# Moving the last output-projection unit to another PSUM pair, with its PE and DVE waits rewritten

A Trainium2 kernel in raw Bass, reviewed for correctness before it was run.

## The reference

~~~python
import math
import jax, jax.numpy as jnp
from jax import lax
import numpy as np
D_MODEL = 1024
BATCH = 1
SEQ = 512
DEPTH = 1
DIFF_HEADS = 4
DIFF_QK_DIM = 64
DIFF_V_DIM = 2 * DIFF_QK_DIM
DIFF_WIDTH = DIFF_HEADS * DIFF_V_DIM
MOBA_HEADS = 8
MOBA_HEAD_DIM = 64
MOBA_WIDTH = MOBA_HEADS * MOBA_HEAD_DIM
MOBA_BLOCK = 256
MOBA_TOPK = 3
MOBA_Q_CHUNK = 16
MIX_WIDTH = DIFF_WIDTH + MOBA_WIDTH
IN_WIDTH = 4 * DIFF_WIDTH + 4 * MOBA_WIDTH
N_BUCKETS = 32
MAX_DISTANCE = 128
N_BIAS_HEADS = DIFF_HEADS + MOBA_HEADS
Q_BLOCK = 128
NORM_EPS = 1e-6
SUBLN_EPS = 1e-5
NEG = -1e30
kernel_name = "hymba_diff_moba_hybrid"
def rmsnorm(x, g, eps=NORM_EPS):
    xf = x.astype(jnp.float32)
    ms = jnp.mean(xf * xf, axis=-1, keepdims=True)
    return (xf * lax.rsqrt(ms + eps) * g.astype(jnp.float32)).astype(x.dtype)
def rel_bucket(dist):
    n = jnp.maximum(dist, 0)
    max_exact = N_BUCKETS // 2
    nf = jnp.maximum(n, 1).astype(jnp.float32)
    large = max_exact + (jnp.log(nf / max_exact) / math.log(MAX_DISTANCE / max_exact)
                         * (N_BUCKETS - max_exact)).astype(jnp.int32)
    large = jnp.minimum(large, N_BUCKETS - 1)
    return jnp.where(n < max_exact, n, large)
def diff_attention(q, k, v, lam, lambda_init, subln_g, bias_tab):
    B, H, S = q.shape[0], q.shape[1], q.shape[2]
    scale = DIFF_QK_DIM ** -0.5
    nqb = S // Q_BLOCK
    q_blocks = jnp.moveaxis(q.reshape(B, H, nqb, Q_BLOCK, 2, DIFF_QK_DIM), 2, 0)
    k_pos = jnp.arange(S)
    def one_block(args):
        qb, blk = args
        q_pos = blk * Q_BLOCK + jnp.arange(Q_BLOCK)
        dist = q_pos[:, None] - k_pos[None, :]
        bias = jnp.moveaxis(bias_tab[rel_bucket(dist)], -1, 0)
        logits = jnp.einsum('bhqcd,bhkcd->bhcqk', qb, k).astype(jnp.float32) * scale
        logits = logits + bias[None, :, None].astype(jnp.float32)
        logits = jnp.where(dist >= 0, logits, -jnp.inf)
        p = jax.nn.softmax(logits, axis=-1)
        w = p[:, :, 0] - lam * p[:, :, 1]
        return jnp.einsum('bhqk,bhkd->bhqd', w.astype(v.dtype), v)
    out = lax.map(one_block, (q_blocks, jnp.arange(nqb)))
    out = jnp.moveaxis(out, 0, 2).reshape(B, H, S, DIFF_V_DIM)
    return rmsnorm(out, subln_g, SUBLN_EPS) * (1.0 - lambda_init)
def moba_attention(q, k, v, bias_tab):
    B, H, S, D = q.shape
    scale = D ** -0.5
    nb = -(-S // MOBA_BLOCK)
    pad = nb * MOBA_BLOCK - S
    kp = jnp.pad(k, ((0, 0), (0, 0), (0, pad), (0, 0)))
    vp = jnp.pad(v, ((0, 0), (0, 0), (0, pad), (0, 0)))
    kb = kp.reshape(B, H, nb, MOBA_BLOCK, D)
    vb = vp.reshape(B, H, nb, MOBA_BLOCK, D)
    k_mean = jnp.mean(kb.astype(jnp.float32), axis=3)
    top = max(1, min(MOBA_TOPK, nb - 1))
    bias_flat = bias_tab.T.reshape(-1)
    head_off = (jnp.arange(H) * N_BUCKETS)[None, :, None, None, None]
    nc = S // MOBA_Q_CHUNK
    q_chunks = jnp.moveaxis(q.reshape(B, H, nc, MOBA_Q_CHUNK, D), 2, 0)
    gather_blocks = jax.vmap(jax.vmap(lambda blocks, idx: blocks[idx]))
    blk_off = jnp.arange(MOBA_BLOCK)
    def one_chunk(args):
        qb, ci = args
        t0 = ci * MOBA_Q_CHUNK
        q_pos = t0 + jnp.arange(MOBA_Q_CHUNK)
        cur = t0 // MOBA_BLOCK
        gate = jnp.einsum('bhqd,bhnd->bhqn', qb.astype(jnp.float32), k_mean)
        gate = jnp.where(jnp.arange(nb) < cur, gate, NEG)
        _, idx = lax.top_k(gate, top)
        valid = idx < cur
        k_sel = gather_blocks(kb, idx)
        v_sel = gather_blocks(vb, idx)
        k_sel_pos = idx[..., None] * MOBA_BLOCK + blk_off
        s_sel = jnp.einsum('bhqd,bhqtkd->bhqtk', qb, k_sel).astype(jnp.float32) * scale
        dist_sel = q_pos[:, None, None] - k_sel_pos
        s_sel = s_sel + bias_flat[head_off + rel_bucket(dist_sel)].astype(jnp.float32)
        s_sel = jnp.where(valid[..., None], s_sel, -jnp.inf)
        s_sel = s_sel.reshape(B, H, MOBA_Q_CHUNK, top * MOBA_BLOCK)
        k_own = lax.dynamic_slice_in_dim(kb, cur, 1, axis=2)[:, :, 0]
        v_own = lax.dynamic_slice_in_dim(vb, cur, 1, axis=2)[:, :, 0]
        dist_own = q_pos[:, None] - (cur * MOBA_BLOCK + blk_off)[None, :]
        bias_own = jnp.moveaxis(bias_tab[rel_bucket(dist_own)], -1, 0)
        s_own = jnp.einsum('bhqd,bhkd->bhqk', qb, k_own).astype(jnp.float32) * scale
        s_own = s_own + bias_own[None].astype(jnp.float32)
        s_own = jnp.where(dist_own >= 0, s_own, -jnp.inf)
        p = jax.nn.softmax(jnp.concatenate([s_sel, s_own], axis=-1), axis=-1)
        p_sel = p[..., :top * MOBA_BLOCK].reshape(B, H, MOBA_Q_CHUNK, top, MOBA_BLOCK)
        p_own = p[..., top * MOBA_BLOCK:]
        return (jnp.einsum('bhqtk,bhqtkd->bhqd', p_sel.astype(v.dtype), v_sel)
                + jnp.einsum('bhqk,bhkd->bhqd', p_own.astype(v.dtype), v_own))
    out = lax.map(one_chunk, (q_chunks, jnp.arange(nc)))
    return jnp.moveaxis(out, 0, 2).reshape(B, H, S, D)
def setup_inputs(seed: int = 0) -> dict:
    key = jax.random.key(seed)
    ks = jax.random.split(key, 8)
    x = jax.random.normal(ks[0], (BATCH, SEQ, D_MODEL), jnp.float32)
    norm_pre_g = 1.0 + 0.02 * jax.random.normal(ks[1], (DEPTH, D_MODEL), jnp.float32)
    w_in = jax.random.normal(ks[2], (DEPTH, D_MODEL, IN_WIDTH), jnp.float32) * D_MODEL ** -0.5
    diff_lambda = 0.1 * jax.random.normal(ks[3], (DEPTH, 4, DIFF_QK_DIM), jnp.float32)
    diff_subln_g = 1.0 + 0.02 * jax.random.normal(ks[4], (DEPTH, DIFF_V_DIM), jnp.float32)
    w_out = jax.random.normal(ks[5], (DEPTH, MIX_WIDTH, D_MODEL), jnp.float32) * MIX_WIDTH ** -0.5
    norm_post_g = 1.0 + 0.02 * jax.random.normal(ks[6], (DEPTH, D_MODEL), jnp.float32)
    rel_bias = 0.2 * jax.random.normal(ks[7], (N_BUCKETS, N_BIAS_HEADS), jnp.float32)
    return {"x": x, "norm_pre_g": norm_pre_g, "w_in": w_in, "diff_lambda": diff_lambda,
            "diff_subln_g": diff_subln_g, "w_out": w_out, "norm_post_g": norm_post_g,
            "rel_bias": rel_bias}
def reference(x, norm_pre_g, w_in, diff_lambda, diff_subln_g, w_out, norm_post_g, rel_bias):
    B, S, _ = x.shape
    splits = [DIFF_WIDTH, 2 * DIFF_WIDTH, 3 * DIFF_WIDTH, 4 * DIFF_WIDTH,
              4 * DIFF_WIDTH + MOBA_WIDTH, 4 * DIFF_WIDTH + 2 * MOBA_WIDTH,
              4 * DIFF_WIDTH + 3 * MOBA_WIDTH]
    bias_diff = rel_bias[:, :DIFF_HEADS]
    bias_moba = rel_bias[:, DIFF_HEADS:]
    for layer in range(DEPTH):
        h = rmsnorm(x, norm_pre_g[layer])
        u = jnp.einsum('bsd,de->bse', h, w_in[layer])
        dq, dk, dv, dg, mq, mk, mv, mg = jnp.split(u, splits, axis=-1)
        lambda_init = 0.8 - 0.6 * math.exp(-0.3 * layer)
        lp = diff_lambda[layer].astype(jnp.float32)
        lam = jnp.exp(jnp.sum(lp[0] * lp[1])) - jnp.exp(jnp.sum(lp[2] * lp[3])) + lambda_init
        to_qk = lambda t: jnp.transpose(t.reshape(B, S, DIFF_HEADS, 2, DIFF_QK_DIM), (0, 2, 1, 3, 4))
        dvh = jnp.transpose(dv.reshape(B, S, DIFF_HEADS, DIFF_V_DIM), (0, 2, 1, 3))
        a_out = diff_attention(to_qk(dq), to_qk(dk), dvh, lam, lambda_init,
                               diff_subln_g[layer], bias_diff)
        a_out = jnp.transpose(a_out, (0, 2, 1, 3)).reshape(B, S, DIFF_WIDTH) * jax.nn.silu(dg)
        to_h = lambda t: jnp.transpose(t.reshape(B, S, MOBA_HEADS, MOBA_HEAD_DIM), (0, 2, 1, 3))
        b_out = moba_attention(to_h(mq), to_h(mk), to_h(mv), bias_moba)
        b_out = jnp.transpose(b_out, (0, 2, 1, 3)).reshape(B, S, MOBA_WIDTH) * jax.nn.silu(mg)
        y = jnp.einsum('bse,ed->bsd', jnp.concatenate([a_out, b_out], axis=-1), w_out[layer])
        x = x + rmsnorm(y, norm_post_g[layer])
    return x
_drawn_inputs = setup_inputs
def setup_inputs(seed=0):
    import zlib
    import numpy as np
    out = dict(_drawn_inputs(seed))
    spreads = {}
    factors = {'diff_lambda': 8.0, 'diff_subln_g': 4.119, 'norm_post_g': 3.88}
    for name, (base, spread) in spreads.items():
        noise = np.random.default_rng([zlib.crc32(name.encode()), seed]).standard_normal(out[name].shape)
        drawn = base * np.exp(spread * noise) if base else spread * noise
        out[name] = __import__('jax').numpy.asarray(drawn.astype(out[name].dtype))
    for name, factor in factors.items():
        out[name] = (out[name] * factor).astype(out[name].dtype)
    return out
~~~

## The kernel before

This version failed with a data race:

~~~text
PsumBankConflict: PSUM bank conflict (core 0): DVE READ(unit_ps) and the earlier PE WRITE(unit_ps) both use PSUM bank 1, partitions 0-31, and nothing orders them: the earlier instruction is PE instruction #1671 and engine DVE is only synchronized with PE instructions through #1651. Two engines may not access one 2048-byte PSUM bank within the same 32-partition quadrant at the same time, reads included and whether or not their bytes overlap (here partitions 0-127 on PE and 0-127 on DVE): the bank is one single-ported RAM per partition and the hardware does not arbitrate. On trn2 the NEFF runs to completion and NRT reports TRAINIUM_NC_ERROR_TYPE_PSUM_COLLISION (NRT_EXEC_COMPLETED_WITH_ERR, code 1004), a colliding read can return corrupted data and a colliding Activation or DVE write is mostly dropped; measured for every pairing of a PE write, an Activation read or write and a DVE read or write in one block, clean across quadrants and across banks. Order the two with a semaphore wait, or put them on different banks. (neuron-cc's scheduler fences such pairs, in a pass concourse does not run; Tile serializes the accesses to each PSUM bank.)
Prior Instruction I-2585 :  PE Matmult out=[dt.float32@unit_ps_set+768:[[1024, 128], [1, 256]]] in=[dt.float16@w_lo_set+3328:[[12288, 128], [1, 256]], dt.float16@q_hi_set+768:[[4096, 128], [1, 128]]] start_tensor_calc=False stop_tensor_calc=False tile_size=(128, 128) tile_position=(0, 0) 
[cut]
~~~

Parts that the change does not touch are left out, as marked.

~~~python
import math
from contextlib import ExitStack
import concourse.bass as bass
from concourse import mybir
def bass_hymba_diff_moba_layer(
    nc: bass.Bass,
    x: bass.AP,
    norm_pre_g: bass.AP,
    w_in: bass.AP,
    diff_lambda: bass.AP,
    diff_subln_g: bass.AP,
    w_out: bass.AP,
    norm_post_g: bass.AP,
    rel_bias: bass.AP,
    out: bass.AP,
):
    fp32 = mybir.dt.float32
    fp16 = mybir.dt.float16
    ALU = mybir.AluOpType
    ACT = mybir.ActivationFunctionType
    P = 128
    SEQ, DM = x.shape[1], x.shape[2]
    TILES = SEQ // P
    KT = DM // P
    WIDTH = SEQ
    DH = 64
    CHUNKS = WIDTH // P
    DIFF_HEADS = 4
    HEADS = rel_bias.shape[1]
    BUCKETS = rel_bias.shape[0]
    MAX_DISTANCE = 128
    NORM_EPS, SUBLN_EPS = 1e-6, 1e-5
    LAMBDA_INIT = 0.8 - 0.6 * math.exp(-0.3 * 0)
    MASKED = -3e38
    W_SCALE = 64.0
    Q_SCALE = DH ** -0.5 / W_SCALE
    U_SCALE = 1.0 / W_SCALE
    ROOT_MEAN = DM ** -0.5
    GATE_SCALE = 2.0 * W_SCALE
    D = WIDTH
    GROUPS = [("v", 0, 2 * D), ("q", 0, 0), ("k", 0, D), ("v", 1, 6 * D), ("q", 1, 4 * D), ("k", 1, 5 * D),
              ("g", 1, 7 * D), ("g", 0, 3 * D)]
    IN_UNITS = len(GROUPS) * TILES
    Y_UNITS = 2 * TILES
    UNITS = IN_UNITS + Y_UNITS
    QUARTERS = 4 * (len(GROUPS) + 2)
    DOWN = list(range(TILES - 1, -1, -1))
# ... lines 48 to 54 left out
    UNIT = {unit_of(u)[:3]: u for u in range(UNITS)}
    STEPS = [(r, t, c) for r in range(2) for t in DOWN for c in range(CHUNKS)]
    NSTEP = len(STEPS)
    SLOTS = NSTEP + 2
    HALF = NSTEP // 2
    FIRST_UNITS = 3 * TILES
    shares = [(2, 1)] * HALF + [(2, 2)] * (HALF // 2) + [(1, 1)] * (HALF // 2) + [(2, 2), (0, 2)]
    quarters = iter((u, q) for u in range(FIRST_UNITS, UNITS) for q in range(4))
    FILL = [tuple([next(quarters) for _ in range(n)] for n in share) for share in shares]
    FILL_END = [[u for part in FILL[j] for u, q in part if q == 3] for j in range(SLOTS)]
    WARM_UP = (8, 2, 8)
    XRES_SLOT = NSTEP - 7
    FILL_LAST = list(quarters)
    LAST_UNITS = [u for u, q in FILL_LAST if q == 3]
    HALF_COLS = WIDTH // 2
    POOL_SPLITS = [1, 3]
    SPLIT_AHEAD = 4
    SPLIT_AT_UNIT = [[u + SPLIT_AHEAD] if u < 2 * TILES else [2 * u - SPLIT_AHEAD, 2 * u - SPLIT_AHEAD + 1]
                     for u in range(FIRST_UNITS)]
    SPLIT_SLOTS = [j for j in range(6 * TILES) if j not in (4, 6, 10, 14)]
    SPLIT_IN_SLOT = [[5 * TILES + n for n, slot in enumerate(SPLIT_SLOTS) if slot == j] for j in range(SLOTS)]
    AT_HALF = {HALF + 4 * (i + 1) + 2 + half: (DOWN[i], half) for i in range(TILES - 1) for half in range(2)}
    AT_ORDER = [(t, half) for t in DOWN for half in range(2)]
    def at_bank(t, half):
        return ((2 * TILES - 1 - t) + (half if t == 0 else 0)) % 2
    TWICE_SLOT = {4 * m - 3: m for m in range(1, 2 * TILES)}
    K_UNITS = [u for u in range(IN_UNITS) if unit_of(u)[0] == "k"]
    POST_SLOT = {STEPS[i][:2]: i + 2 for i in range(NSTEP) if i % 4 == 3}
    PT_ORDER_X = [("x", 0, 0), ("x", 0, 1), ("x", 2, 0)]
    SCORE_USES_X = 2
    PT_ORDER = list(PT_ORDER_X)
# ... lines 86 to 88 left out
    PT_USE = {k: n for n, k in enumerate(PT_ORDER)}
    X_USES = len(PT_ORDER_X)
    X_PARTS = [2] + [1] * (TILES - 1)
# ... lines 92 to 99 left out
    ROW = SEQ + P
    bias_rows = nc.dram_tensor("bias_rows", (HEADS, ROW), fp32, kind="Internal")
# ... lines 102 to 110 left out
    with ctx:
        def sb(name, shape, dt=fp32):
            return ctx.enter_context(nc.sbuf_tensor(name, shape, dt))
        def sem(name):
            return ctx.enter_context(nc.semaphore(name))
# ... lines 116 to 171 left out
        unit_ps = ctx.enter_context(nc.psum_tensor("unit_ps", [P, 2, 512], fp32))
        score_ps = ctx.enter_context(nc.psum_tensor("score_ps", [P, 2, 512], fp32))
        pt_ps = ctx.enter_context(nc.psum_tensor("pt_ps", [P, 2, 512], fp32))
        o_ps = ctx.enter_context(nc.psum_tensor("o_ps", [P, 2, 512], fp32))
# ... lines 176 to 247 left out
        def _(sp):
# ... lines 249 to 304 left out
            sp.wait_ge(g_turned, 1)
            sp.dma_start(g_row[:, :], norm_post_g[0].partition_broadcast(P)).then_inc(gpost_loaded, 16)
            for u in range(1, FIRST_UNITS):
                for n in SPLIT_AT_UNIT[u]:
# ... lines 309 to 326 left out
            for i, t in enumerate(DOWN[:-1]):
                sp.wait_ge(y_ready, i + 1)
                sp.dma_start(out_v[t], y_sb[:, t % 2, :]).then_inc(stored[t % 2], 16)
            for half in range(2):
                cols = slice(half * WIDTH, (half + 1) * WIDTH)
                sp.wait_ge(y_ready, TILES + half)
                sp.dma_start(out_v[0][:, cols], y_sb[:, 0, cols]).then_inc(stored_last, 16)
            sp.wait_ge(stored[0], 16)
            sp.wait_ge(stored[1], 16 * 2)
            sp.wait_ge(stored_last, 16 * 2)
        @block.gpsimd
        def _(pool):
# ... lines 339 to 344 left out
            def split_hi_part(n):
# ... lines 346 to 349 left out
                for half in range(2):
                    last = nc.gpsimd.tensor_scalar(w_hi[:, g % 3, k + half, :], src[:, half, :],
                                                   g_cols[:, k + half:k + half + 1], 1.0, ALU.mult, ALU.mult)
                last.then_inc(pool_split_hi, 1)
            for t in range(TILES):
                pool.wait_ge(x_squared, t + 1)
# ... lines 356 to 359 left out
                else:
                    nc.gpsimd.tensor_scalar(x_ms[:, t:t + 1], x_sq[:, t:t + 1], NORM_EPS, 1.0,
                                            ALU.add, ALU.mult).then_inc(x_mean, 1)
                pool.wait_ge(x_mean, t + 1)
                nc.gpsimd.tensor_tensor(x_rstd[:, t:t + 1], x_ms[:, t:t + 1], minus_half[:, 0:1],
# ... lines 365 to 369 left out
            for b in range(BUCKETS):
                lo = first_distance(b)
                hi = first_distance(b + 1) if b + 1 < BUCKETS else SEQ + 1
                last = nc.gpsimd.tensor_copy(row_sb[:, P - 1 + lo:P - 1 + hi],
                                             rel_t[:, b:b + 1].to_broadcast([HEADS, hi - lo]))
                if b == BUCKETS - 1:
                    last.then_inc(row_built, 1)
            pool.wait_ge(small_loaded, 32)
            keep = (1.0 - LAMBDA_INIT) ** 2
            for i, t in enumerate(DOWN):
                pool.wait_ge(sub_squared, DIFF_HEADS * (i + 1))
                nc.gpsimd.tensor_scalar(sub_ms[:, t, :], sub_sq[:, t, :], 1.0 / (2 * DH * keep),
                                        SUBLN_EPS / keep, ALU.mult, ALU.add).then_inc(sub_mean, 1)
                pool.wait_ge(sub_mean, i + 1)
                nc.gpsimd.tensor_tensor(sub_rstd[:, t, :], sub_ms[:, t, :], minus_half[:, :],
# ... lines 385 to 387 left out
                nc.gpsimd.tensor_tensor(rows, rows, sub_rstd[:, t, :].unsqueeze(2).to_broadcast([P, DIFF_HEADS, P]),
                                        ALU.mult).then_inc(sub_scaled, 1)
                pool.wait_ge(sub_scaled, i + 1)
                nc.gpsimd.tensor_tensor(rows, rows, subln[:, :].unsqueeze(1).to_broadcast([P, DIFF_HEADS, P]),
                                        ALU.mult).then_inc(diff_normed, 1)
            for i, t in enumerate(DOWN):
                pool.wait_ge(y_squared, 2 * i + 1)
                nc.gpsimd.tensor_scalar(y_part[:, t:t + 1], y_sq[:, t, 0:1], NORM_EPS * W_SCALE ** 2, 1.0,
                                        ALU.add, ALU.mult).then_inc(y_part_ready, 1)
                pool.wait_ge(y_part_ready, i + 1)
                pool.wait_ge(y_squared, 2 * (i + 1))
                nc.gpsimd.tensor_tensor(y_ms[:, t:t + 1], y_sq[:, t, 1:2], y_part[:, t:t + 1],
                                        ALU.add).then_inc(y_mean, 1)
                pool.wait_ge(y_mean, i + 1)
                if t == 0:
                    pool.wait_ge(y_squared, 2 * TILES + 1)
                    nc.gpsimd.tensor_tensor(y_last_ms[:, :], y_last_sq[:, :], y_ms[:, 0:1],
                                            ALU.add).then_inc(y_mean, 1)
# ... lines 406 to 409 left out
                nc.gpsimd.tensor_tensor(y_rstd[:, t:t + 1], y_ms[:, t:t + 1], minus_half[:, 0:1],
                                        ALU.pow).then_inc(y_rstd_ready, 1)
        @block.tensor
        def _(pe):
            def x_transposes(t, part=0):
                pe.wait_ge(xs_ready, x_count(t, part))
                if t >= 2:
                    pe.wait_ge(ht_ready, x_count(t - 2, X_PARTS[t - 2] - 1))
                n = KT // X_PARTS[t]
                for k in range(part * n, (part + 1) * n):
                    last = nc.tensor.transpose(xt_banks[t % 2][:, k // 4, (k % 4) * P:(k % 4 + 1) * P],
                                               x_sb[:, t, k * P:(k + 1) * P], ident[:, :])
                last.then_inc(pt_ready if t % 2 == 0 else score_ready, 1)
            def warm_up(n):
                for _ in range(n):
                    nc.tensor.matmul(unit_ps[:, 1, 0:P], ident[:, :], ident[:, :], start=True, stop=True)
            def unit_quarter(u, q):
                kind, half, i, g = unit_of(u)
                bank = unit_ps[:, u % 2, :]
                if q == 0:
                    if u >= IN_UNITS + 2:
                        pe.wait_ge(y_weighted, u - 1 - IN_UNITS)
                    elif u >= 2:
                        pe.wait_ge(unit_freed, u - 1)
                    if kind == "y":
                        pe.wait_ge(at_ready, 2 * (TILES - i))
                    else:
                        pe.wait_ge(ht_ready, x_count(i if kind in "vg" else TILES - 1))
                if (u, q) == (0, 2):
                    pe.wait_ge(ht_ready, 2)
                pe.wait_ge(split_lo, 4 * g + q + 1)
                for k in (2 * q, 2 * q + 1):
                    wh, wl = w_hi[:, g % 3, k, :], w_lo[:, g % 3, k, :]
                    if kind in "qk":
                        cols = slice(i * P, (i + 1) * P)
                        terms = [(wh[:, cols], ht[:, 0, k, :]), (wh[:, cols], ht[:, 1, k, :]),
                                 (wl[:, cols], ht[:, 0, k, :])]
                    elif kind == "y":
                        ah, al = at_hi[:, i % 2, k, :], at_lo[:, i % 2, k, :]
                        terms = [(ah, wh), (ah, wl), (al, wh)]
                    else:
                        rows = slice(i * P, (i + 1) * P)
                        hh, hl = ht[:, 0, k, rows], ht[:, 1, k, rows]
                        terms = [(hh, wh), (hh, wl), (hl, wh)]
                    for n, (a, b) in enumerate(terms):
                        last = nc.tensor.matmul(bank, a, b, start=(k == 0 and n == 0),
                                                stop=(k == KT - 1 and n == 2))
                if q == 3:
                    last.then_inc(unit_done, 1)
            def last_unit():
                _, _, i, g = unit_of(UNITS - 1)
                pe.wait_ge(y_weighted, UNITS - 2 - IN_UNITS)
                pe.wait_ge(at_ready, 2 * TILES)
                pe.wait_ge(split_lo, 4 * (g + 1))
                for half in range(2):
                    cols = slice(half * HALF_COLS, (half + 1) * HALF_COLS)
                    for k in range(KT):
                        wh, wl = w_hi[:, g % 3, k, cols], w_lo[:, g % 3, k, cols]
                        ah, al = at_hi[:, i % 2, k, :], at_lo[:, i % 2, k, :]
                        for n, (a, b) in enumerate(((ah, wh), (ah, wl), (al, wh))):
                            last = nc.tensor.matmul(unit_ps[:, (UNITS - 1) % 2, cols], a, b,
                                                    start=(k == 0 and n == 0), stop=(k == KT - 1 and n == 2))
                    last.then_inc(last_half_done, 1)
            def scores(i):
                r, t, c = STEPS[i]
                ch, n = r * CHUNKS + c, (t + 1) * P
                pe.wait_ge(q_doubled, 64 * (i // 4 + 1))
                pe.wait_ge(unit_freed, UNIT["q", r, c] + 1)
                pe.wait_ge(k_paired, 64 * (K_UNITS.index(UNIT["k", r, c]) + 1))
                if i >= 1:
                    pe.wait_ge(logits_ready, 2 * i)
                rows = slice(t * P, (t + 1) * P)
                for m in range(2):
                    nc.tensor.matmul(score_ps[:, m, 0:n], q_twice[:, (i // 4) % 2, m, c, :],
                                     k_pair[:, m, ch, 0:n], start=True, stop=False)
                for m in range(2):
                    part = slice(m * DH, (m + 1) * DH)
                    last = nc.tensor.matmul(score_ps[:, m, 0:n], q_lo[part, ch, rows],
                                            k_pair[part, m, ch, 0:n], start=False, stop=True)
                last.then_inc(score_ready, 1)
            def p_transposes(i):
                r, t, c = STEPS[i]
                if r == 0:
                    pe.wait_ge(combined, i + 1)
                else:
                    pe.wait_ge(exp_done, 2 * (i + 1))
                if pt_use("p", i):
                    pe.wait_ge(pt_freed, pt_use("p", i))
                for m in range(1 + r):
                    for k in range(t + 1):
                        cols = slice(k * P, (k + 1) * P)
                        last = nc.tensor.transpose(pt_ps[:, m, cols], probs[:, i % 2, m, cols], ident[:, :])
                last.then_inc(pt_ready, 1)
            def values(i):
                r, t, c = STEPS[i]
                o = i // 4
                if i % 4 == 0 and o >= 2:
                    pe.wait_ge(o_freed, o - 1)
                pe.wait_ge(unit_freed, UNIT["v", r, t] + 1)
                pe.wait_ge(pt_freed, pt_use("p", i) + 1)
                width = 2 * DH // (1 + r)
                for m in range(1 + r):
                    col = c * P + m * width
                    src = slice(r * WIDTH + col, r * WIDTH + col + width)
                    for k in range(t + 1):
                        ks = slice(k * P, (k + 1) * P)
                        ph, pl = pt_hi[:, i % 2, m, ks], pt_lo[:, i % 2, m, ks]
                        for n, (a, b) in enumerate(((ph, v_hi), (ph, v_lo), (pl, v_hi))):
                            last = nc.tensor.matmul(o_ps[:, o % 2, col:col + width], a, b[:, k, src],
                                                    start=(k == 0 and n == 0), stop=(k == t and n == 2))
                last.then_inc(values_done, 1)
            def a_transposes(t, half):
                pe.wait_ge(gated, TILES - t)
                pe.wait_ge(diff_gated, TILES - t)
                n = AT_ORDER.index((t, half))
                if half and t:
                    pe.wait_ge(at_ready, n)
                for e in range(CHUNKS):
                    cols = slice(e * P, (e + 1) * P)
                    last = nc.tensor.transpose(o_ps[:, at_bank(t, half), cols], gates[:, half, t, cols],
                                               ident[:, :])
                last.then_inc(at_turned, 1)
            pe.wait_ge(consts_ready, 2)
            warm_up(WARM_UP[0])
            pe.wait_ge(gpre_loaded, 16)
            nc.tensor.transpose(unit_ps[:, 0, 0:KT], g_rows[:, :], ident[0:KT, 0:KT]).then_inc(g_turned, 1)
            warm_up(WARM_UP[1])
            for part in range(X_PARTS[0]):
# ... lines 538 to 546 left out
            for j in range(SLOTS):
                if j < NSTEP:
                    scores(j)
                for u, q in FILL[j][0]:
# ... lines 551 to 553 left out
                if j >= 2:
                    values(j - 2)
                if 1 <= j <= NSTEP:
                    p_transposes(j - 1)
                for u, q in FILL[j][1]:
                    unit_quarter(u, q)
            for half in range(2):
                a_transposes(0, half)
            for u, q in FILL_LAST:
                if u < UNITS - 1:
                    unit_quarter(u, q)
            last_unit()
        @block.scalar
        def _(act):
            last_square = []
            def square(dst, src, done, count, scale=ROOT_MEAN):
                if last_square:
                    act.wait_ge(*last_square.pop())
                n = src.shape[-1]
                nc.scalar.activation(junk[:, 0:n], src, ACT.Square, scale=scale, accum_out=dst).then_inc(done, 1)
                last_square.append((done, count))
            def split(n):
                g, k = n // 4, 2 * (n % 4)
                act.wait_ge(w_loaded[n % 4], 16 * (n // 4 + 1))
                if g >= 3:
                    act.wait_ge(unit_done, 4 * (g - 2))
                src = stage[:, n % 4, :].rearrange("p (k n) -> p k n", k=2)
                if g < len(GROUPS):
                    if n == 0:
                        act.wait_ge(g_scaled, 1)
                    nc.scalar.activation(w_hi[:, g % 3, k, :], src[:, 0, :], ACT.Copy, scale=g_cols[:, k:k + 1])
                    nc.scalar.activation(w_hi[:, g % 3, k + 1, :], src[:, 1, :], ACT.Copy,
                                         scale=g_cols[:, k + 1:k + 2]).then_inc(split_hi, 1)
                else:
                    nc.scalar.activation(w_hi[:, g % 3, k:k + 2, :], src, ACT.Copy,
                                         scale=W_SCALE).then_inc(split_hi, 1)
            def unit(u):
                kind, r, i, g = unit_of(u)
                if u == UNITS - 1:
                    for half, dst in enumerate((y_sq[:, i, r:r + 1], y_last_sq[:, :])):
                        act.wait_ge(last_half_done, half + 1)
                        square(dst, unit_ps[:, u % 2, half * HALF_COLS:(half + 1) * HALF_COLS], y_squared,
                               u - IN_UNITS + 1 + half)
                    return
                act.wait_ge(unit_done, u + 1)
                if kind == "y":
                    square(y_sq[:, i, r:r + 1], unit_ps[:, u % 2, :], y_squared, u - IN_UNITS + 1)
                    return
                src = unit_ps[:, u % 2, :]
                if kind == "g":
                    act.wait_ge(unit_freed, u - 1)
                    act.wait_ge(logits_ready, NSTEP)
                    if r == 0 and TILES - 1 - i >= 2:
                        act.wait_ge(diff_gated, TILES - 2 - i)
                    ins = nc.scalar.activation(tanh_sb[:, u % 2, :], src, ACT.Tanh, scale=0.5 * U_SCALE)
                elif kind == "v":
                    ins = nc.scalar.activation(v_hi[:, i, r * WIDTH:(r + 1) * WIDTH], src, ACT.Copy,
                                               scale=U_SCALE)
                elif kind == "q":
                    ins = nc.scalar.activation(q_hi[:, r * CHUNKS + i, :], src, ACT.Copy, scale=Q_SCALE)
                else:
                    if K_UNITS.index(u) >= 2:
                        act.wait_ge(k_paired, 64 * (K_UNITS.index(u) - 1))
                    ins = nc.scalar.activation(k_natural[:, u % 2, 0, :], src, ACT.Copy, scale=U_SCALE)
                ins.then_inc(unit_read, 1)
            def x_hi(t, part=0):
                if t % 2 == 0:
                    act.wait_ge(pt_ready, PT_USE["x", t, part] + 1)
                else:
                    act.wait_ge(score_ready, t // 2 + 1)
                dst, src = x_part(t, part)
                nc.scalar.activation(dst[:, 0], src, ACT.Copy).then_inc(ht_hi_ready, 1)
            def exps(i):
                r, t, c = STEPS[i]
                n = (t + 1) * P
                if i >= 2:
                    act.wait_ge(pt_ready, PT_USE["p", i - 2] + 1)
                for m in range(2):
                    act.wait_ge(logits_ready, 2 * i + m + 1)
                    nc.scalar.activation(probs[:, i % 2, m, 0:n], neglog[:, i % 2, m, 0:n], ACT.Exp,
                                         bias=negmax[:, i, m:m + 1], scale=-1.0,
# ... lines 635 to 651 left out
            def x_square(t):
                act.wait_ge(x_loaded[t], 16)
                square(x_sq[:, t:t + 1], x_sb[:, t, 0:DM // X_PARTS[t]], x_squared, t + 1)
            x_square(0)
            x_hi(0, 0)
# ... lines 657 to 672 left out
            for j in range(SLOTS):
                if j < NSTEP:
                    exps(j)
                if j in AT_HALF:
                    a_hi(*AT_HALF[j])
                if j >= 1 and j <= NSTEP:
                    p_hi(j - 1)
                for n in SPLIT_IN_SLOT[j]:
                    split(n)
                for u in FILL_END[j]:
                    unit(u)
                for (r, t), s in POST_SLOT.items():
                    if s == j - 1 and r == 0:
                        act.wait_ge(o_freed, TILES - t)
                        for h in range(DIFF_HEADS):
                            square(sub_sq[:, t, h:h + 1], gates[:, 0, t, h * P:(h + 1) * P], sub_squared,
                                   DIFF_HEADS * (TILES - 1 - t) + h + 1, scale=1.0)
            for half in range(2):
                a_hi(0, half)
            for u in LAST_UNITS:
                unit(u)
        @block.vector
        def _(dve):
            def split(n):
                g, k = n // 4, 2 * (n % 4)
                if n in POOL_SPLITS:
                    dve.wait_ge(pool_split_hi, POOL_SPLITS.index(n) + 1)
                else:
                    dve.wait_ge(split_hi, n + 1 - sum(m < n for m in POOL_SPLITS))
                src = stage[:, n % 4, :].rearrange("p (k n) -> p k n", k=2)
                if g < len(GROUPS):
                    nc.vector.scalar_tensor_tensor(w_lo[:, g % 3, k, :], src[:, 0, :], g_cols[:, k:k + 1],
                                                   w_hi[:, g % 3, k, :], ALU.mult, ALU.subtract)
                    nc.vector.scalar_tensor_tensor(w_lo[:, g % 3, k + 1, :], src[:, 1, :],
                                                   g_cols[:, k + 1:k + 2], w_hi[:, g % 3, k + 1, :], ALU.mult,
                                                   ALU.subtract).then_inc(split_lo, 1)
                else:
                    nc.vector.scalar_tensor_tensor(w_lo[:, g % 3, k:k + 2, :], src, W_SCALE,
                                                   w_hi[:, g % 3, k:k + 2, :], ALU.mult,
                                                   ALU.subtract).then_inc(split_lo, 1)
            def unit(u):
                kind, r, i, g = unit_of(u)
                src = unit_ps[:, u % 2, :]
                if u == UNITS - 1:
                    for half in range(2):
                        dve.wait_ge(last_half_done, half + 1)
                        cols = slice(half * HALF_COLS, (half + 1) * HALF_COLS)
                        ycols = slice(r * WIDTH + half * HALF_COLS, r * WIDTH + (half + 1) * HALF_COLS)
                        nc.vector.tensor_tensor(y_sb[:, i % 2, ycols], src[:, cols], g_row[:, ycols], ALU.mult)\
                            .then_inc(y_weighted, 1)
                    return
                if kind == "y":
                    dve.wait_ge(y_squared, u - IN_UNITS + 1)
                    if u == IN_UNITS:
                        dve.wait_ge(gpost_loaded, 16)
                    if i < 2:
                        dve.wait_ge(stored[i % 2], 16)
                    cols = slice(r * WIDTH, (r + 1) * WIDTH)
                    nc.vector.tensor_tensor(y_sb[:, i % 2, cols], src, g_row[:, cols], ALU.mult)\
                        .then_inc(y_weighted, 1)
                    return
                dve.wait_ge(unit_read, u + 1)
                if kind == "g" and r == 0:
                    nc.vector.scalar_tensor_tensor(tanh_sb[:, u % 2, :], tanh_sb[:, u % 2, :], 1.0, src,
                                                   ALU.add, ALU.mult).then_inc(unit_freed, 1)
                    dve.wait_ge(unit_freed, u + 1)
                    dve.wait_ge(diff_normed, TILES - i)
                    nc.vector.tensor_tensor(gates[:, 0, i, :], gates[:, 0, i, :], tanh_sb[:, u % 2, :],
                                            ALU.mult).then_inc(diff_gated, 1)
                    return
                if kind == "g":
                    dve.wait_ge(k_paired, 64 * len(K_UNITS))
                    ins = nc.vector.scalar_tensor_tensor(gates[:, r, i, :], tanh_sb[:, u % 2, :], 1.0, src,
                                                         ALU.add, ALU.mult)
                else:
                    if kind == "v":
                        hi, lo = (a[:, i, r * WIDTH:(r + 1) * WIDTH] for a in (v_hi, v_lo))
                    elif kind == "q":
                        hi, lo = (a[:, r * CHUNKS + i, :] for a in (q_hi, q_lo))
                    else:
                        hi, lo = k_natural[:, u % 2, 0, :], k_natural[:, u % 2, 1, :]
                    ins = nc.vector.scalar_tensor_tensor(lo, src, Q_SCALE if kind == "q" else U_SCALE, hi,
                                                         ALU.mult, ALU.subtract)
                ins.then_inc(unit_freed, 1)
            def x_norm(t, part=0):
                dve.wait_ge(x_rstd_ready, t + 1)
                n = DM // X_PARTS[t]
                cols = slice(part * n, (part + 1) * n)
                nc.vector.tensor_scalar(x_sb[:, t, cols], x_sb[:, t, cols], x_rstd[:, t:t + 1], 1.0,
                                        ALU.mult, ALU.mult).then_inc(xs_ready, 1)
            def x_lo(t, part=0):
                dve.wait_ge(ht_hi_ready, x_count(t, part))
                dst, src = x_part(t, part)
                nc.vector.tensor_tensor(dst[:, 1], src, dst[:, 0], ALU.subtract).then_inc(ht_ready, 1)
            def logits(i):
                r, t, c = STEPS[i]
# ... lines 769 to 772 left out
                for m in range(2):
                    h = c if r == 0 else DIFF_HEADS + 2 * c + m
                    nc.vector.tensor_tensor_reduce(out=neglog[:, i % 2, m, 0:n], in0=score_ps[:, m, 0:n],
                                                   in1=strips[:, h, 0:n][:, ::-1], scale=-1.0, scalar=-MASKED,
                                                   op0=ALU.add, op1=ALU.min,
                                                   accum_out=negmax[:, i, m:m + 1]).then_inc(logits_ready, 1)
            def normalizers(i):
                r, t, c = STEPS[i]
                n = (t + 1) * P
                dve.wait_ge(exp_done, 2 * (i + 1))
                nc.vector.reciprocal(rsums[:, i, :], sums[:, i, :]).then_inc(rsum_ready, 1)
                if r == 0:
                    dve.wait_ge(rsum_ready, i + 1)
                    if i == 0:
                        dve.wait_ge(lam_ready, 1)
                    nc.vector.scalar_tensor_tensor(ratio[:, i:i + 1], rsums[:, i, 1:2], neglam[:, :],
                                                   sums[:, i, 0:1], ALU.mult, ALU.mult).then_inc(ratio_ready, 1)
                    dve.wait_ge(ratio_ready, i + 1)
                    p0, p1 = probs[:, i % 2, 0, 0:n], probs[:, i % 2, 1, 0:n]
                    nc.vector.scalar_tensor_tensor(p0, p1, ratio[:, i:i + 1], p0, ALU.mult,
                                                   ALU.add).then_inc(combined, 1)
            def p_lo(i):
                r, t, c = STEPS[i]
                n = (t + 1) * P
                dve.wait_ge(pt_read, pt_use("p", i) + 1)
                nc.vector.tensor_tensor(pt_lo[:, i % 2, 0:1 + r, 0:n], pt_ps[:, 0:1 + r, 0:n],
                                        pt_hi[:, i % 2, 0:1 + r, 0:n], ALU.subtract).then_inc(pt_freed, 1)
            def a_lo(t, half):
                dve.wait_ge(at_read, AT_ORDER.index((t, half)) + 1)
                chunks = slice(half * CHUNKS, (half + 1) * CHUNKS)
                nc.vector.scalar_tensor_tensor(
                    at_lo[:, t % 2, chunks, :].rearrange("p e s -> p (e s)"), o_ps[:, at_bank(t, half), :],
                    1.0 / GATE_SCALE, at_hi[:, t % 2, chunks, :].rearrange("p e s -> p (e s)"), ALU.mult,
                    ALU.subtract).then_inc(at_ready, 1)
            def head_rows(r, t, dst):
                i0 = r * HALF + 4 * (TILES - 1 - t)
                o = i0 // 4
# ... lines 810 to 812 left out
                f = rsums[:, i0:i0 + 4, 0] if r == 0 else rsums[:, i0:i0 + 4, :].rearrange("p i m -> p (i m)")
                nc.vector.tensor_tensor(dst.rearrange("p (h d) -> p h d", h=heads),
                                        o_ps[:, o % 2, :].rearrange("p (h d) -> p h d", h=heads),
                                        f.unsqueeze(2).to_broadcast([P, heads, WIDTH // heads]),
                                        ALU.mult).then_inc(o_freed, 1)
            def gate_moba(t):
                i = TILES - 1 - t
# ... lines 820 to 822 left out
                dve.wait_ge(o_freed, TILES + i + 1)
                nc.vector.tensor_tensor(gates[:, 1, t, :], heads_out[:, :], gates[:, 1, t, :],
                                        ALU.mult).then_inc(gated, 1)
            def finish_rows(t):
                i = TILES - 1 - t
                parts = 1 if t else 2
                dve.wait_ge(y_weighted, 2 * (i + 1) + (t == 0))
                dve.wait_ge(y_rstd_ready, i + 1)
                if i == 0:
                    dve.wait_ge(xres_loaded, 16)
                for part in range(parts):
                    cols = slice(part * DM // parts, (part + 1) * DM // parts)
                    nc.vector.scalar_tensor_tensor(y_sb[:, t % 2, cols], y_sb[:, t % 2, cols],
                                                   y_rstd[:, t:t + 1], stage[:, t, cols], ALU.mult,
                                                   ALU.add).then_inc(y_ready, 1)
            dve.wait_ge(x_loaded[0], 16)
            nc.vector.tensor_tensor_reduce(out=heads_out[:, :], in0=x_sb[:, 0, DM // 2:], in1=x_sb[:, 0, DM // 2:],
                                           scale=1.0 / DM, scalar=NORM_EPS, op0=ALU.mult, op1=ALU.add,
                                           accum_out=x_half_sq[:, :]).then_inc(x_half_squared, 1)
            dve.wait_ge(g_turned, 1)
            nc.vector.tensor_scalar(g_cols[:, :], unit_ps[:, 0, 0:KT], W_SCALE, 1.0, ALU.mult,
                                    ALU.mult).then_inc(g_scaled, 1)
            dve.wait_ge(g_scaled, 1)
            x_norm(0, 0)
# ... lines 847 to 859 left out
            for i in range(2):
                nc.vector.tensor_tensor_reduce(out=heads_out[:, i * DH:(i + 1) * DH], in0=lam_in[:, 2 * i, :],
                                               in1=lam_in[:, 2 * i + 1, :], scale=1.0, scalar=0.0,
                                               op0=ALU.mult, op1=ALU.add,
                                               accum_out=lam_dot[:, i:i + 1]).then_inc(lam_dots, 1)
            for u in range(FIRST_UNITS):
# ... lines 866 to 870 left out
                if u == 2:
                    dve.wait_ge(lam_exps, 1)
                    nc.vector.scalar_tensor_tensor(neglam[:, :], lam_exp[:, 1:2], -LAMBDA_INIT,
                                                   lam_exp[:, 0:1], ALU.add, ALU.subtract)\
                        .then_inc(lam_ready, 1)
# ... lines 876 to 905 left out
_INS = ["x", "norm_pre_g", "w_in", "diff_lambda", "diff_subln_g", "w_out", "norm_post_g", "rel_bias"]
def kernel(**inputs):
# ... lines 908 to 913 left out
    for name in _INS:
        a = _np.ascontiguousarray(inputs[name])
        arrays[f"in_{name}_dram"] = a
        args.append(nc.dram_tensor(f"in_{name}_dram", a.shape, _mybir.dt.from_np(a.dtype),
                                   kind="ExternalInput").ap())
    shape = arrays["in_x_dram"].shape
    args.append(nc.dram_tensor("out_dram", shape, _mybir.dt.float32, kind="ExternalOutput").ap())
# ... lines 921 to 924 left out
~~~

## The change

The last output-projection unit is computed in two column halves so that its squares and gain multiply can start before the whole unit is finished. Each half now accumulates in its own bank of `score_ps`, which is idle once all logits have been read, so PE can fill one half while the other is being read. ACT squares a half first and DVE multiplies it by the gain afterwards, so the two readers never share a bank at the same time. PE waits for the last logits instead of for an earlier `unit_ps` user.

~~~diff
--- before.py
+++ after.py
@@ -457,18 +457,18 @@
                 if q == 3:
                     last.then_inc(unit_done, 1)
             def last_unit():
                 _, _, i, g = unit_of(UNITS - 1)
-                pe.wait_ge(y_weighted, UNITS - 2 - IN_UNITS)
+                pe.wait_ge(logits_ready, 2 * NSTEP)
                 pe.wait_ge(at_ready, 2 * TILES)
                 pe.wait_ge(split_lo, 4 * (g + 1))
                 for half in range(2):
                     cols = slice(half * HALF_COLS, (half + 1) * HALF_COLS)
                     for k in range(KT):
                         wh, wl = w_hi[:, g % 3, k, cols], w_lo[:, g % 3, k, cols]
                         ah, al = at_hi[:, i % 2, k, :], at_lo[:, i % 2, k, :]
                         for n, (a, b) in enumerate(((ah, wh), (ah, wl), (al, wh))):
-                            last = nc.tensor.matmul(unit_ps[:, (UNITS - 1) % 2, cols], a, b,
+                            last = nc.tensor.matmul(score_ps[:, half, 0:HALF_COLS], a, b,
                                                     start=(k == 0 and n == 0), stop=(k == KT - 1 and n == 2))
                     last.then_inc(last_half_done, 1)
             def scores(i):
                 r, t, c = STEPS[i]
@@ -591,10 +591,9 @@
                 kind, r, i, g = unit_of(u)
                 if u == UNITS - 1:
                     for half, dst in enumerate((y_sq[:, i, r:r + 1], y_last_sq[:, :])):
                         act.wait_ge(last_half_done, half + 1)
-                        square(dst, unit_ps[:, u % 2, half * HALF_COLS:(half + 1) * HALF_COLS], y_squared,
-                               u - IN_UNITS + 1 + half)
+                        square(dst, score_ps[:, half, 0:HALF_COLS], y_squared, u - IN_UNITS + 1 + half)
                     return
                 act.wait_ge(unit_done, u + 1)
                 if kind == "y":
                     square(y_sq[:, i, r:r + 1], unit_ps[:, u % 2, :], y_squared, u - IN_UNITS + 1)
@@ -714,12 +713,11 @@
                 kind, r, i, g = unit_of(u)
                 src = unit_ps[:, u % 2, :]
                 if u == UNITS - 1:
                     for half in range(2):
-                        dve.wait_ge(last_half_done, half + 1)
-                        cols = slice(half * HALF_COLS, (half + 1) * HALF_COLS)
+                        dve.wait_ge(y_squared, u - IN_UNITS + 1 + half)
                         ycols = slice(r * WIDTH + half * HALF_COLS, r * WIDTH + (half + 1) * HALF_COLS)
-                        nc.vector.tensor_tensor(y_sb[:, i % 2, ycols], src[:, cols], g_row[:, ycols], ALU.mult)\
+                        nc.vector.tensor_tensor(y_sb[:, i % 2, ycols], score_ps[:, half, 0:HALF_COLS], g_row[:, ycols], ALU.mult)\
                             .then_inc(y_weighted, 1)
                     return
                 if kind == "y":
                     dve.wait_ge(y_squared, u - IN_UNITS + 1)
~~~

## The check

The check is the build for the chip, then a run in the instruction-level simulator with its race detector on. The run must end, and the outputs must be finite and agree with the reference within bounds. The ways it can end:

A. it passes
B. a data race: two accesses to the same memory (SBUF, PSUM or DRAM) that nothing orders, a PSUM bank conflict among them
C. a semaphore race: a wait that different increments can meet, or an increment or clear that is not ordered with a wait and can change what the wait sees
D. deadlock or hang: instructions wait on each other for ever, whether the build finds the cycle, the simulator stops, or the run times out
E. NaN or inf turns up in an output or on the way
F. wrong values: finite, but they differ from the reference by more than the check allows
G. a read of memory that was never written or still holds another tile's data, or an access out of bounds
H. the build refuses the kernel: no space, an operand or instruction that the hardware rules do not allow, or a check of the builder such as low-precision accumulation
I. the chip stops the program with an error

## The review, before the run

The constants are TILES = 4, IN_UNITS = 32, UNITS = 40 and NSTEP = 32. The last unit is u = 39, with tile 0, second half, and weight group 9 in slot 0.

**The old conflict.** PE wrote columns 256:512 of `unit_ps` bank 1 while DVE read columns 0:256 of the same bank. `score_ps` is `[P, 2, 512]` fp32, so index `half` selects a whole 2 KiB bank. PE filling bank 1 while ACT or DVE reads bank 0 is therefore legal.

**ACT against DVE on one half.** The old code released both engines on `last_half_done`. DVE now waits `y_squared >= u - IN_UNITS + 1 + half`, which is 8 and then 9. ACT increments `y_squared` once per y unit: 1 to 7 for units 32 to 38, then 8 and 9 for the two halves. Each DVE read follows ACT's read of that bank. ACT waited on `last_half_done`, so PE's writes are ordered before DVE transitively. Units 32 to 38 already rely on the same chain.

**Earlier users of `score_ps`.**
- Scores are read only by DVE in `logits`, which increments `logits_ready` twice per step, 64 in all. `pe.wait_ge(logits_ready, 2 * NSTEP)` is exactly the final count.
- `exps` reads `neglog` in SBUF, not PSUM.
- The early x transposes of odd tiles also use `score_ps`. Their readers were fenced before the first scores.
- `a_transposes` writes `o_ps`.

**The dropped wait.** `y_weighted >= 6` protected unit 37's data in `unit_ps` bank 1, which unit 39 no longer writes. The remaining operands are fenced separately:
- `at_ready >= 8` covers `at_hi`/`at_lo` slot 0.
- `split_lo >= 40` covers group 9.
- No later split or `a_hi` rewrites those slots.

Unit 38 still waits `y_weighted >= 5`, which covers unit 36 in bank 0.

**Fill list.** There are 112 quarters after the first units. The shares take 48 + 32 + 16 + 6 = 102. The last ten are 37 q2 and q3, all of 38 and all of 39. The `u < UNITS - 1` test skips only unit 39, so `last_unit` computes it once.

**PSUM accumulation.** Each half begins with `start=True` in its own bank and runs 24 matmuls. The score groups there are closed. The start flag clears the old bits, and only columns 0:256 are read afterwards. A 128 by 256 fp32 output fits one bank.

**Deadlock.** PE waits for less than before. DVE waits for ACT, ACT waits for PE, and PE waits for no result of unit 39. DVE makes nine `y_weighted` increments, which meets the `2 * 4 + 1` in `finish_rows(0)`.

**Tail after the old stop.**
- Pool takes `y_sq[:, 0, 0:1]` after count 7, `y_sq[:, 0, 1:2]` after 8 and `y_last_sq` after 9.
- `y_part_ready` and `y_mean` order the adds.
- `finish_rows(0)` raises `y_ready` to 4 and 5, the values SP waits for.
- `stored[0]` reaches 16, `stored[1]` 32 and `stored_last` 32.
- Slot 0 of `y_sb` was freed by the `stored[0]` wait taken in unit 38.

**Numerics and layout.** The columns of `w_hi`, `g_row` and `y_sb` keep their old offsets; only the PSUM address moved. The squares of the two 256-column halves still add up to those of the unit's 512 columns. `junk` reuse is fenced by `last_square`. DVE takes one PSUM input and one SBUF input.

**Selection semantics.** With 512 tokens and 256-token blocks, top-k is 1, so the MoBA half reduces to full causal attention, which the kernel computes.

**Least trusted place.** Pool's tail for tile 0 is partly hidden: the visible `y_rstd` line reads `y_ms`, so the omitted lines must use `y_last_ms` behind `y_mean >= 5`. The earlier run stopped before the end, so the final comparison was not shown either. Neither is touched by this change.

Chances: A 0.88, B 0.04, C 0.01, D 0.01, E 0.01, F 0.03, G 0.01, H 0.005, I 0.005.

Forecast: A.

## The result

The version passed the check. It also gave the right result on a Trainium2 chip.

## Why

The earlier run decides what was wrong. Its message names a PE write to `unit_ps_set+768`, 256 columns wide. With 512 columns to a bank, that is bank 1, columns 256:512, the second half of the last unit. The operand offsets agree: `w_lo_set+3328` is 6·512 + 256, so k = 6, and `q_hi_set+768` is 6·128, again k = 6. The pair (`ah`, `wl`) at k = 6 is the twentieth matmul of its half. The message puts DVE in step with PE only through #1651, twenty instructions before #1671. This fits a DVE released by the first `last_half_done` and reading columns 0:256 while PE filled the rest of the same bank.

**PE against the readers.** The new output is `score_ps[:, half, 0:HALF_COLS]`. The tensor is `[P, 2, 512]` in fp32, so `half` chooses a whole 2 KiB bank. While PE fills bank 1, the readers of the first half are in bank 0. The conflict unit is a bank per 32-partition quadrant, so disjoint columns would not have been enough. Shifting the halves to two column ranges of one `score_ps` bank would have kept the old fault (not run).

**ACT against DVE.** In the old text both engines waited `last_half_done, half + 1` and then read the same half of bank 1, with no order between the two reads. The Trainium skill, page "PSUM — Partial Sum Buffer", counts read against read as a collision too. The new line `dve.wait_ge(y_squared, u - IN_UNITS + 1 + half)` waits for 8, then 9. ACT reaches 7 after units 32 to 38, and the two halves of unit 39 make 8 and 9. So DVE enters each bank after ACT's square of it, and ACT entered after `last_half_done`.

That one wait now carries PE's order as well. Had it lacked `+ half`, DVE would have needed only 8 for the second half. That count implies only the first `last_half_done`, which would leave the bank 1 read unordered with PE's writes (not run). Changing the bank but keeping DVE on `last_half_done` would have left the two reads unordered (not run).

**The earlier life of score_ps.** Its last readers are the `logits` of step 31. `pe.wait_ge(logits_ready, 2 * NSTEP)` asks for 64, and 32 steps give two increments each. The order seems to exist already. `p_transposes(31)` waits `exp_done` for 64, and `exps(31)` waits `logits_ready` up to 64 before its exponentials. The new wait states the order plainly; a run without it is not shown.

**The dropped wait.** `y_weighted` at 6 meant that unit 37 had left `unit_ps` bank 1. Unit 39 no longer writes there. Its operands keep `at_ready` at 8 and `split_lo` at 40. Unit 38 writes bank 0 and still waits `y_weighted` at 5, which covers unit 36.

**Progress and values.** No PE wait depends on a result of unit 39, so the longer chain PE, ACT, DVE has no cycle. DVE makes 7 + 2 = 9 increments of `y_weighted`, the number `finish_rows(0)` asks for. Each half starts its own accumulation with `start=True` in its own bank. The columns of `w_hi`, `g_row` and `y_sb` did not change.

No run shows either part of the change alone. The earlier run reported the PE and DVE pair; the ACT and DVE overlap, and ACT's read of the first half beside PE's writes to the same bank, are read from the code.

## On a chip

A simulator pass leaves open what two engines do when they really overlap in time and how closely the chip's arithmetic follows the simulator. Here the chip run gave the right result, and the PSUM page of the skill says that separate banks run clean, so the layout does not depend on lucky timing.

## The review in hindsight

The forecast was right. The deciding step was to count `y_squared` in full: "DVE now waits `y_squared >= u - IN_UNITS + 1 + half`, which is 8 and then 9", with units 32 to 38 giving 1 to 7. That closed both the read against read and the order of PE's writes before DVE. The other deciding step was to see that `half` selects a bank and not a column range.

One line was thinner than it could be: "Their readers were fenced before the first scores" is stated with no code. The line is visible. Units of kind q and k wait `pe.wait_ge(ht_ready, x_count(i if kind in "vg" else TILES - 1))`, so, if `x_count`, whose definition is left out, counts the parts in order, PE has seen every x part through `x_lo`, which itself follows `x_hi`, before any score. The review also did not note that the order given by the new `logits_ready` wait seems already to follow from `exp_done`. Neither point changes the result.

## What to carry to other kernels

When a PSUM output is split so that it can be read early, give each part its own bank: disjoint columns of one bank still conflict. Then look at every pair of engines on that bank, two readers included, and chain them. When a wait on the producer is replaced by a wait on another reader, count that reader's semaphore per part, because the one number now has to carry the producer's order too. When a tensor is borrowed from an earlier phase, find its last reader and the wait that covers it, and check what the removed wait used to protect.
